# Additive attention masks through the PE: how mask and score matmuls are tiled, grouped and ordered in `scores` and `maps`

A Trainium2 kernel in Tile, reviewed for correctness before it was run.

## The reference

~~~python
import math
import jax, jax.numpy as jnp
from jax import lax
import numpy as np
D_MODEL = 1024
BATCH = 1
SEQ = 256
DEPTH = 2
H_A = 8
D_A = 64
H_I = 4
D_I = 64
TOPK_MAX = 256
H_B = 4
D_B = 64
D_FF = 2816
CONV_W = 3
PLE_DIM = 256
ROPE_THETA = 10000.0
Q_BLOCK = 128
EPS = 1e-6
W_A = H_A * D_A
W_B = H_B * 2 * D_B
N_IN = W_A + D_A + D_A + H_I * D_I + D_I + H_I + 2 * (H_B * 2 * D_B) + W_B + 2 * D_MODEL
kernel_name = 'hybrid_dsa_diffattn_convffn_ple'
def _split_points():
    sizes = [W_A, D_A, D_A, H_I * D_I, D_I, H_I, H_B * 2 * D_B, H_B * 2 * D_B, W_B, D_MODEL, D_MODEL]
    pts, acc = [], 0
    for s in sizes[:-1]:
        acc += s
        pts.append(acc)
    return pts
def rms_norm(x, g):
    xf = x.astype(jnp.float32)
    y = xf * lax.rsqrt(jnp.mean(xf * xf, axis=-1, keepdims=True) + EPS)
    return (y * g.astype(jnp.float32)).astype(x.dtype)
def rope_tables(length, dim):
    inv = 1.0 / (ROPE_THETA ** (jnp.arange(0, dim, 2, dtype=jnp.float32) / dim))
    ang = jnp.arange(length, dtype=jnp.float32)[:, None] * inv[None, :]
    return jnp.cos(ang), jnp.sin(ang)
def apply_rope(x, cos, sin):
    half = x.shape[-1] // 2
    shape = (cos.shape[0],) + (1,) * (x.ndim - 3) + (half,)
    c, s = cos.reshape(shape), sin.reshape(shape)
    xf = x.astype(jnp.float32)
    x1, x2 = xf[..., :half], xf[..., half:]
    return jnp.concatenate([x1 * c - x2 * s, x2 * c + x1 * s], axis=-1).astype(x.dtype)
def gather_rows(t, idx):
    return jax.vmap(lambda tb, ib: tb[ib])(t, idx)
def token_mixers(u, w_in, g_qa, g_ka, g_qb, g_kb, lam_q1, lam_k1, lam_q2, lam_k2,
                 g_subln, w_branch_a, w_branch_b, w_out, lam_init, cos, sin):
    bsz, length, _ = u.shape
    k_top = min(TOPK_MAX, length // 4)
    proj = u @ w_in
    qa, ka, va, qi, ki, wi, qb, kb, vb, gate_a, gate_b = jnp.split(proj, _split_points(), axis=-1)
    qa = apply_rope(rms_norm(qa.reshape(bsz, length, H_A, D_A), g_qa), cos, sin)
    ka = apply_rope(rms_norm(ka, g_ka), cos, sin)
    qi = apply_rope(qi.reshape(bsz, length, H_I, D_I), cos, sin)
    ki = apply_rope(ki, cos, sin)
    wi = wi * (H_I ** -0.5 * D_I ** -0.5)
    qb = apply_rope(rms_norm(qb.reshape(bsz, length, H_B, 2, D_B), g_qb), cos, sin)
    kb = apply_rope(rms_norm(kb.reshape(bsz, length, H_B, 2, D_B), g_kb), cos, sin)
    q1, q2 = qb[..., 0, :], qb[..., 1, :]
    k1, k2 = kb[..., 0, :], kb[..., 1, :]
    vb = vb.reshape(bsz, length, H_B, 2 * D_B)
    lam = (jnp.exp(jnp.sum(lam_q1.astype(jnp.float32) * lam_k1.astype(jnp.float32)))
           - jnp.exp(jnp.sum(lam_q2.astype(jnp.float32) * lam_k2.astype(jnp.float32))) + lam_init)
    scale_a = D_A ** -0.5
    scale_b = D_B ** -0.5
    s_pos = jnp.arange(length)
    def qslice(t, start):
        return lax.dynamic_slice_in_dim(t, start, Q_BLOCK, axis=1)
    def block(start):
        t_pos = start + jnp.arange(Q_BLOCK)
        causal = s_pos[None, :] <= t_pos[:, None]
        rel = jax.nn.relu(jnp.einsum('bthd,bsd->bths', qslice(qi, start), ki).astype(jnp.float32))
        iscore = jnp.einsum('bths,bth->bts', rel, qslice(wi, start).astype(jnp.float32))
        iscore = jnp.where(causal[None], iscore, -jnp.inf)
        _, sel = lax.top_k(iscore, k_top)
        k_sel = gather_rows(ka, sel)
        v_sel = gather_rows(va, sel)
        logit = jnp.einsum('bthd,btkd->bthk', qslice(qa, start), k_sel).astype(jnp.float32) * scale_a
        valid = (sel <= t_pos[None, :, None])[:, :, None, :]
        attn_a = jax.nn.softmax(jnp.where(valid, logit, -jnp.inf), axis=-1)
        o_a = jnp.einsum('bthk,btkd->bthd', attn_a.astype(va.dtype), v_sel)
        s1 = jnp.einsum('bthd,bshd->bhts', qslice(q1, start), k1).astype(jnp.float32) * scale_b
        s2 = jnp.einsum('bthd,bshd->bhts', qslice(q2, start), k2).astype(jnp.float32) * scale_b
        a1 = jax.nn.softmax(jnp.where(causal, s1, -jnp.inf), axis=-1)
        a2 = jax.nn.softmax(jnp.where(causal, s2, -jnp.inf), axis=-1)
        o_b = jnp.einsum('bhts,bshe->bthe', (a1 - lam * a2).astype(vb.dtype), vb)
        return o_a, o_b
    starts = jnp.arange(0, length, Q_BLOCK, dtype=jnp.int32)
    o_a, o_b = lax.map(block, starts)
    o_a = jnp.moveaxis(o_a, 0, 1).reshape(bsz, length, W_A)
    o_b = jnp.moveaxis(o_b, 0, 1).reshape(bsz, length, H_B, 2 * D_B)
    o_b = (rms_norm(o_b, g_subln) * (1.0 - lam_init)).reshape(bsz, length, W_B)
    mix = jax.nn.sigmoid(gate_a) * (o_a @ w_branch_a) + jax.nn.sigmoid(gate_b) * (o_b @ w_branch_b)
    return mix @ w_out
def conv_ffn(u, w_up, conv_w, conv_b, w_down):
    up = u @ w_up
    pad = jnp.pad(up, ((0, 0), (CONV_W - 1, 0), (0, 0)))
    length = up.shape[1]
    conv = conv_b + sum(pad[:, j:j + length] * conv_w[j] for j in range(CONV_W))
    gate, val = jnp.split(conv, 2, axis=-1)
    return (jax.nn.gelu(gate, approximate=True) * val) @ w_down
def setup_inputs(seed: int = 0) -> dict:
    key = jax.random.key(seed)
    ks = jax.random.split(key, 24)
    f32 = jnp.float32
    def nrm(k, shape, scale):
        return jax.random.normal(k, shape, f32) * scale
    def gain(k, shape):
        return 1.0 + 0.05 * jax.random.normal(k, shape, f32)
    return {
        'x': nrm(ks[0], (BATCH, SEQ, D_MODEL), 1.0),
        'p': nrm(ks[1], (DEPTH, BATCH, SEQ, PLE_DIM), 1.0),
        'g_mix_norm': gain(ks[2], (DEPTH, D_MODEL)),
        'w_in': nrm(ks[3], (DEPTH, D_MODEL, N_IN), D_MODEL ** -0.5),
        'g_qa': gain(ks[4], (DEPTH, D_A)),
        'g_ka': gain(ks[5], (DEPTH, D_A)),
        'g_qb': gain(ks[6], (DEPTH, D_B)),
        'g_kb': gain(ks[7], (DEPTH, D_B)),
        'lam_q1': nrm(ks[8], (DEPTH, D_B), 0.1),
        'lam_k1': nrm(ks[9], (DEPTH, D_B), 0.1),
        'lam_q2': nrm(ks[10], (DEPTH, D_B), 0.1),
        'lam_k2': nrm(ks[11], (DEPTH, D_B), 0.1),
        'g_subln': gain(ks[12], (DEPTH, 2 * D_B)),
        'w_branch_a': nrm(ks[13], (DEPTH, W_A, D_MODEL), W_A ** -0.5),
        'w_branch_b': nrm(ks[14], (DEPTH, W_B, D_MODEL), W_B ** -0.5),
        'w_out': nrm(ks[15], (DEPTH, D_MODEL, D_MODEL), D_MODEL ** -0.5),
        'g_ffn_norm': gain(ks[16], (DEPTH, D_MODEL)),
        'w_up': nrm(ks[17], (DEPTH, D_MODEL, 2 * D_FF), D_MODEL ** -0.5),
        'conv_w': nrm(ks[18], (DEPTH, CONV_W, 2 * D_FF), CONV_W ** -0.5),
        'conv_b': nrm(ks[19], (DEPTH, 2 * D_FF), 0.02),
        'w_down': nrm(ks[20], (DEPTH, D_FF, D_MODEL), D_FF ** -0.5),
        'g_ple_norm': gain(ks[21], (DEPTH, D_MODEL)),
        'w_ple_gate': nrm(ks[22], (DEPTH, D_MODEL, D_MODEL), D_MODEL ** -0.5),
        'w_ple_proj': nrm(ks[23], (DEPTH, PLE_DIM, D_MODEL), PLE_DIM ** -0.5),
    }
def reference(x, p, g_mix_norm, w_in, g_qa, g_ka, g_qb, g_kb, lam_q1, lam_k1, lam_q2, lam_k2,
              g_subln, w_branch_a, w_branch_b, w_out, g_ffn_norm, w_up, conv_w, conv_b, w_down,
              g_ple_norm, w_ple_gate, w_ple_proj):
    length = x.shape[1]
    cos, sin = rope_tables(length, D_A)
    h = x
    for i in range(DEPTH):
        lam_init = 0.8 - 0.6 * math.exp(-0.3 * i)
        u = rms_norm(h, g_mix_norm[i])
        h = h + token_mixers(u, w_in[i], g_qa[i], g_ka[i], g_qb[i], g_kb[i], lam_q1[i], lam_k1[i],
                             lam_q2[i], lam_k2[i], g_subln[i], w_branch_a[i], w_branch_b[i], w_out[i],
                             lam_init, cos, sin)
        h = h + conv_ffn(rms_norm(h, g_ffn_norm[i]), w_up[i], conv_w[i], conv_b[i], w_down[i])
        ple_gate = jax.nn.sigmoid(rms_norm(h, g_ple_norm[i]) @ w_ple_gate[i])
        h = h + ple_gate * (p[i].astype(h.dtype) @ w_ple_proj[i])
    return h
_drawn_inputs = setup_inputs
def setup_inputs(seed=0):
    import zlib
    import numpy as np
    out = dict(_drawn_inputs(seed))
    spreads = {}
    factors = {'g_qa': 6.04,
     'g_ka': 5.461,
     'lam_q1': 3.551,
     'lam_k2': 3.165,
     'conv_b': 2.766,
     'g_ple_norm': 4.495}
    for name, (base, spread) in spreads.items():
        noise = np.random.default_rng([zlib.crc32(name.encode()), seed]).standard_normal(out[name].shape)
        drawn = base * np.exp(spread * noise) if base else spread * noise
        out[name] = __import__('jax').numpy.asarray(drawn.astype(out[name].dtype))
    for name, factor in factors.items():
        out[name] = (out[name] * factor).astype(out[name].dtype)
    return out
~~~

## The kernel before

This version failed with a data race:

~~~text
PsumBankConflict: PSUM bank conflict (core 0): PE WRITE(tp_814) and the earlier PE WRITE(tp_814) both use PSUM bank 6, partitions 0-31, and nothing orders them: the earlier instruction is PE instruction #296 and engine PE is only synchronized with PE instructions through #250. PSUM collision: two Tensor Engine matmuls from different row tiles (stationary operands at SBUF partitions 0 and 64, tiling mode 64x128) write the same PSUM bank quadrant (partitions 0-127 and 0-127) without ordering. The PE array runs different row tiles of one tiling mode concurrently; on trn2 this is NRT error 1004 (PSUM_COLLISION) at 4 or more fp32 columns per matmul and silently wrong sums at 1-2 columns. Order the two with a semaphore wait, or put them on different banks. (neuron-cc's scheduler fences such pairs, in a pass concourse does not run; Tile serializes the accesses to each PSUM bank.)
Prior Instruction I-816 :  PE Matmult out=[dt.float32@tp_814_set+128:[[512, 128], [256, 2], [1, 128]]] in=[dt.bfloat16@cmb_126_set:[[128, 64], [0, 2], [1, 128]], dt.bfloat16@identb_124_set:[[128, 64], [1, 128]]] start_tensor_calc=True stop_tensor_calc=False tile_size=(64, 128) tile_position=(0, 0) ldweights=False 
[cut]
~~~

Parts that the change does not touch are left out, as marked.

~~~python
import math
from contextlib import ExitStack
import concourse.bass as bass
import concourse.tile as tile
from concourse import mybir
from concourse.masks import make_identity
from concourse._compat import with_exitstack
F32 = mybir.dt.float32
F32R = mybir.dt.float32r
BF16 = mybir.dt.bfloat16
AF = mybir.ActivationFunctionType
ALU = mybir.AluOpType
AX = mybir.AxisListType
PSUM = bass.MemoryType.PSUM
P = 128
L = 256
D = 1024
DEPTH = 2
DFF = 2816
NF = DFF // P
KD = D // P
TOPK = 64
EPS = 1e-6
NEG = -1.0e30
SENT = -3.0e38
SENT_T = -2.0e38
C_IDX, C_QB, C_KB, C_VB, C_QA, C_G, C_BR, C_OUT, C_PP, C_UP, C_DN, C_PG = (
    0, 4, 8, 12, 16, 20, 36, 44, 52, 54, 98, 120)
NCHUNK = 128
CW = 1024
RAWS, SPLITS, AHEAD = 5, 7, 5
NALL = DEPTH * NCHUNK
N_IDX = 452
NBLK = 18
N_WARM = (7, 2)
HALF = [slice(0, 512), slice(512, D)]
LIMIT_US = 3.5
LAG_US = 0.25
SIDE_US = 2
P_TOPK = 2
MA, MB = 0.9, 0.9
EXP_US = (1.75, 2.2)
BANK_US = 0.9
TAIL_K = 4
T_AT = 1
BEHIND_US = 2
MORE = (1, 2)
TAB_US = 1.8
MID_N = 3
MID_0 = 2
MID_M = 2
MID_P = 2
POOL_0 = 6
NONE = (0.0, 0.0, 0.0)
# ... lines 55 to 57 left out
class Side:
# ... lines 59 to 62 left out
    def room(self, n):
        return all(self.free[(self.taken + j) % 4] <= self.pe for j in range(n))
    def spawn(self, gen, prio=1):
        self.threads.append([prio, gen, 0.0, 0])
# ... lines 67 to 111 left out
def decoder_kernel(ctx: ExitStack, tc: tile.TileContext, x, pT, ws, fc, tb, gf, rope, out):
    nc = tc.nc
    const = ctx.enter_context(tc.tile_pool(name="const", bufs=1))
    wpool = ctx.enter_context(tc.tile_pool(name="wpool", bufs=1))
    blk = ctx.enter_context(tc.tile_pool(name="blk", bufs=NBLK))
    sm = ctx.enter_context(tc.tile_pool(name="sm", bufs=2))
    T2 = dict(tag="t2", bufs=10)
    ps_acc = ctx.enter_context(tc.tile_pool(name="ps_acc", bufs=4, space=PSUM))
    ps_tp = ctx.enter_context(tc.tile_pool(name="ps_tp", bufs=4, space=PSUM))
    ctx.enter_context(tc.manual_schedule())
    side = Side()
    h = const.tile([P, 2, D], F32, name="h")
    xv = x.rearrange("(i p) d -> p i d", p=P)
    fcs = [const.tile([P, 193], F32, name=f"fc{l}") for l in range(DEPTH)]
    nc.scalar.dma_start(fcs[0][:, 0:16], fc[0][:, 0:16])
    warm = sm.tile([P, 1024], BF16, name="warm", **T2)
    nc.vector.memset(warm, 0.0)
    mhalf = const.tile([P, 8], F32, name="mhalf")
    nc.vector.memset(mhalf, -0.5)
    nc.scalar.activation(sm.tile([P, 8], F32, name="pw", bufs=4), mhalf, AF.Copy)
    ident = const.tile([P, P], F32, name="ident")
    make_identity(nc, ident)
    wps = ps_acc.tile([P, 512], F32, name="acc")
    def warm_up(n):
        for _ in range(n):
            nc.tensor.matmul(wps, warm[:, :P], warm[:, :512], start=True, stop=True)
    warm_up(N_WARM[0])
    raws, parts = {}, {}
    nx = {"dma": 0, "hi": 0, "lo": 0, "cur": 0, "held": 0}
    def on_pool(c):
        return C_UP + POOL_0 <= c < C_DN
    def dma_next(step=CW):
        l, c = divmod(nx["dma"], NCHUNK)
        raw = wpool.tile([P, CW], F32, name="raw", bufs=RAWS)
# ... lines 146 to 149 left out
    def split_hi():
        raw = raws[nx["hi"]]
        wh = wpool.tile([P, CW], F32R, name="wh", bufs=SPLITS)
        wl = wpool.tile([P, CW], F32R, name="wl", bufs=SPLITS)
# ... lines 154 to 157 left out
    def split_lo():
        raw = raws.pop(nx["lo"])
        wh, wl = parts[nx["lo"]]
        if on_pool(nx["lo"] % NCHUNK):
            a, b = slice(0, CW // 2 + 2), slice(CW // 2, CW)
            nc.vector.tensor_sub(wl[:, a], raw[:, a], wh[:, a].bitcast(F32))
            nc.gpsimd.tensor_tensor(wl[:, b], raw[:, b], wh[:, b].bitcast(F32), op=ALU.subtract)
# ... lines 165 to 171 left out
    def split_piece(a, n):
        if a == 0:
            parts[nx["hi"]] = (wpool.tile([P, CW], F32R, name="wh", bufs=SPLITS),
                               wpool.tile([P, CW], F32R, name="wl", bufs=SPLITS))
# ... lines 176 to 190 left out
    def chunk(l, c):
        nx["cur"] = nx["held"] = idx = l * NCHUNK + c
        prepare(idx + 1, idx + 1)
        return parts.pop(idx)
    def tick():
        side.tick()
# ... lines 197 to 199 left out
    def stream(l, c0, n=512):
        cur = {}
        def w(q):
# ... lines 203 to 205 left out
            wh, wl = cur[c]
            return wh[:, r * 512:r * 512 + n], wl[:, r * 512:r * 512 + n]
        return w
    for c in range(2):
        nc.sync.dma_start(h[:, :, c * 256:(c + 1) * 256], xv[:, :, c * 256:(c + 1) * 256])
        dma_next(512)
    nc.sync.dma_start(h[:, :, HALF[1]], xv[:, :, HALF[1]])
    tbs = [sm.tile([P, 512], F32, name=f"tbl{l}", **T2) for l in range(1)]
    rp = const.tile([P, 2, 2, 64], F32, name="rp")
# ... lines 215 to 223 left out
    cm = const.tile([P, L], F32, name="cm")
# ... lines 225 to 227 left out
    identb = const.tile([P, P], BF16, name="identb")
    nc.gpsimd.tensor_copy(identb, ident)
    cmb = const.tile([P, P], BF16, name="cmb")
    nc.gpsimd.tensor_copy(cmb, cm[:, P:])
    def rpow(dst, src, mul, add):
        n = src.shape[-1]
        t = sm.tile([P, 8], F32, name="pw", bufs=4)
        nc.gpsimd.tensor_scalar(t[:, :n], src, mul, add, op0=ALU.mult, op1=ALU.add)
        nc.gpsimd.tensor_tensor(dst, t[:, :n], mhalf[:, :n], op=ALU.pow)
    def sq_half(ss, hf, tiles=(0, 1)):
        for i in tiles:
            junk = sm.tile([P, 512], F32, name="junk", **T2)
            nc.scalar.activation(junk, h[:, i, HALF[hf]], AF.Square, scale=1.0 / 32, accum_out=ss[hf][:, i:i + 1])
    def new_ss():
        return [sm.tile([P, 2], F32, name=f"ss{a}") for a in range(2)]
    def rstd(ss, c=slice(0, 2)):
        rs = sm.tile([P, 2], F32, name="rstd", bufs=2)[:, c]
        t = sm.tile([P, 2], F32, name="sst", bufs=2)[:, c]
        nc.gpsimd.tensor_scalar(t, ss[0][:, c], 1.0, EPS, op0=ALU.mult, op1=ALU.add)
        nc.gpsimd.tensor_tensor(t, t, ss[1][:, c], op=ALU.add)
        nc.gpsimd.tensor_tensor(rs, t, mhalf[:, c], op=ALU.pow)
        return rs
    def b4(name, dt=F32):
        return blk.tile([P, 4, L], dt, tag="blk", name=name)
    def tp(shape):
        side.free[side.taken % 4] = side.pe + BANK_US
        side.taken += 1
        return ps_tp.tile(shape, F32, name="tp")
    class HL:
        def __init__(self, name, n=KD):
            self.t = [b4(name, F32R).rearrange("p (k a) t -> p k a t", a=2) for _ in range(n // 2)]
        def hi(self, k):
            return self.t[k // 2][:, k % 2, 0, :]
        def lo(self, k):
            return self.t[k // 2][:, k % 2, 1, :]
        def pair(self, k):
            return self.t[k // 2][:, k % 2, :, :]
        def two(self, k, cols=slice(0, L)):
            return (self.t[k // 2][:, :, a, cols] for a in range(2))
    def split_T2(srcs, hf, k0, scale, x, between=None):
        hi, lo = x.two(4 * hf + k0)
        n = 1 if callable(scale) else 2
        pts = []
        for a in range(0, 2, n):
            pt = tp([P, 2, L])[:, :n, :]
            pts.append(pt)
            for j in range(n):
                for i in range(2):
                    c = (k0 + a + j) * P
                    nc.tensor.transpose(pt[:, j, i * P:(i + 1) * P], srcs[i][:, c:c + P], ident)
        for a in range(0, 2, n):
            s = scale if n == 2 else scale(4 * hf + k0 + a)
# ... lines 280 to 294 left out
    def gemm_a(x, ks, weights, n, evict, mid=None, before_evict=None, outer=0, quiet=False):
        acc = [ps_acc.tile([P, 512], F32, name="acc") for _ in range(2)]
# ... lines 297 to 300 left out
        for s, (q, tiles) in enumerate(steps):
# ... lines 302 to 306 left out
            for i in tiles:
                a, b = x.hi(ks[q])[:, i * P:(i + 1) * P], x.lo(ks[q])[:, i * P:(i + 1) * P]
                o = acc[i][:, :n]
                nc.tensor.matmul(o, a, wh, start=q == 0, stop=False)
                nc.tensor.matmul(o, a, wl, start=False, stop=False)
                nc.tensor.matmul(o, b, wh, start=False, stop=q == nk - 1)
                side.pe += 0.65
                done += 1
# ... lines 315 to 321 left out
    def tables(l, t):
# ... lines 323 to 325 left out
        for gi, nm in enumerate(("qa", "ka", "qb", "kb")):
            rt[nm] = sm.tile([P, 2, 2, 64], F32, name=f"rt_{nm}", bufs=1)
        gsub = sm.tile([P, 1], F32, name="gsub")
        nlam = sm.tile([P, 1], F32, name="nlam")
        env = dict(rt=rt, gsub=gsub, nlam=nlam)
        def work():
# ... lines 332 to 340 left out
            lm = sm.tile([P, 4], F32, name="lm")
            lj = sm.tile([P, 2, 64], F32, name="lj", bufs=1)
# ... lines 343 to 348 left out
            nc.vector.tensor_scalar(nlam, nlam, -lam_init, None, op0=ALU.add)
        return env, work()
    def rope_rows(dst, src, n, tabs, i, dup=False):
        m1 = sm.tile([P, 8, 64], F32, name="m1", **T2)[:, :n, :]
        m2 = sm.tile([P, 8, 64], F32, name="m2", **T2)[:, :n, :]
# ... lines 354 to 358 left out
        if dup:
            nc.vector.tensor_add(dst, m1.broadcast_to([P, 2, 64]), m2.broadcast_to([P, 2, 64]))
        else:
            nc.vector.tensor_add(dst, m1, m2)
    def head_ss(src, n):
        sq = sm.tile([P, 8, 64], F32, name="sq", **T2)[:, :n, :]
        ss = sm.tile([P, 8], F32, name="hss", bufs=3)
        nc.scalar.activation(sq, src, AF.Square)
        nc.vector.reduce_sum(ss[:, :n], sq, axis=AX.X)
        return ss[:, :n]
    def transposed(srcs, nb, dst):
        for b0 in range(0, nb, 2):
            n = min(2, nb - b0)
            pt = tp([P, 2, L])
            for j in range(n):
                for i in range(2):
                    nc.tensor.transpose(pt[:, j, i * P:(i + 1) * P],
                                        srcs[i][:, (b0 + j) * P:(b0 + j + 1) * P], ident)
            nc.scalar.activation(dst[:, b0:b0 + n, :], pt[:, :n, :], AF.Copy)
    u = HL("u")
    ss = new_ss()
    g0 = fcs[0][:, 0:8]
    def begin(k0):
        split_T2([h[:, i, HALF[0]] for i in range(2)], 0, k0, lambda k: g0[:, k:k + 1], u,
                 lambda j: split_piece(j * 512, 512))
    begin(0)
    warm_up(N_WARM[1])
    begin(2)
    env, th = tables(0, tbs[0])
    for l in range(DEPTH):
        f = fcs[l]
        g_mix, g_ple = f[:, 0:8], f[:, 8:16]
        cw = f[:, 16:192].rearrange("p (f c) -> p f c", c=4)
        rt, gsub, nlam = env["rt"], env["gsub"], env["nlam"]
        flags.clear()
        st = {}
        def mid():
            for k0 in (0, 2):
                split_T2([h[:, i, HALF[1]] for i in range(2)], 1, k0, lambda k: g_mix[:, k:k + 1], u)
                if l == 0:
                    prepare(3 + k0 // 2, 3 + k0 // 2)
            if l:
                norm()
        def more():
            prepare(nx["lo"] + MORE[0], nx["lo"] + MORE[1])
        def norm():
            if l == 0:
                side.dve += BEHIND_US
                side.spawn(th, 0)
                sq_half(ss, 0)
            sq_half(ss, 1)
            st["rs"] = rstd(ss)
            st["rsh"] = sm.tile([P, 2], F32, name="rsh")
            nc.gpsimd.tensor_scalar(st["rsh"], st["rs"], 0.5, None, op0=ALU.mult)
        def project(c0, n, name, mid=None):
            pr = [sm.tile([P, 512], F32, name=f"pr{name}", **T2) for _ in range(2)]
            def ev(i, acc):
                nc.scalar.activation(pr[i][:, :n], acc[:, :n], AF.Copy, scale=st["rs"][:, i:i + 1])
            gemm_a(u, range(KD), stream(l, c0, n), n, ev, mid)
            return pr
        kT = sm.tile([P, L], F32, name="kT", bufs=1)
        kiT = sm.tile([P, L], F32, name="kiT", bufs=1)
        va = sm.tile([P, 2, 64], F32, name="va", bufs=1)
        qT, rqs, mask = {}, {}, [None, None]
        def index_side(pi):
            kk, iq, wvs = [], [], []
            for i in range(2):
                v = pi[i]
                nc.scalar.activation(va[:, i, :], v[:, 64:128], AF.Copy)
                kki = sm.tile([P, 4, 64], F32, name="kk")
                rope_rows(kki[:, 0:2, :], v[:, 0:64].unsqueeze(1), 1, rt["ka"], i, dup=True)
                rope_rows(kki[:, 2:4, :], v[:, 384:448].unsqueeze(1), 1, rt["i"], i, dup=True)
                rk = sm.tile([P, 1], F32, name="rk")
                rpow(rk, head_ss(v[:, 0:64].unsqueeze(1), 1), 1.0 / 64, EPS)
                iqi = sm.tile([P, 4, 64], F32, name="iq")
                rope_rows(iqi, v[:, 128:384].rearrange("p (a b) -> p a b", b=64), 4, rt["i"], i)
                nc.scalar.activation(kki[:, 0:2, :], kki[:, 0:2, :], AF.Copy, scale=rk)
                wv = sm.tile([P, 4], F32, name="wv")
                nc.vector.tensor_scalar(wv, v[:, 448:452], 0.0625, None, op0=ALU.mult)
                kk.append(kki.rearrange("p a b -> p (a b)"))
                iq.append(iqi.rearrange("p a b -> p (a b)"))
                wvs.append(wv)
                yield 0.0, 2.8, 0.0
            yield Room(2)
            pt = tp([P, 2, L])
            for j in range(2):
                for i in range(2):
                    nc.tensor.transpose(pt[:, j, i * P:(i + 1) * P], kk[i][:, j * P:(j + 1) * P], ident)
            nc.scalar.activation(kT, pt[:, 0, :], AF.Copy)
            nc.scalar.activation(kiT, pt[:, 1, :], AF.Copy)
            iqT = sm.tile([P, 2, L], F32, name="iqT", **T2)
            transposed(iq, 2, iqT)
            yield 0.9, 0.0, 1.2
            rels = []
            for i in range(2):
                S = P * (i + 1)
                yield Room(2)
                rel = b4("rel")[:, :, :S]
                ps = [tp([P, 2, L]) for _ in range(2)]
                for b in range(2):
                    for r in range(2):
                        nc.tensor.matmul(ps[r][:, b, :S], iqT[r * 64:(r + 1) * 64, b, i * P:(i + 1) * P],
                                         kiT[r * 64:(r + 1) * 64, :S], start=True, stop=True)
                for r in range(2):
                    nc.scalar.activation(rel[:, r:4:2, :], ps[r][:, :, :S], AF.Relu)
                rels.append(rel)
                yield 0.85 * (i + 1), 0.0, 0.9
            side.spawn(select_side(rels, wvs), P_TOPK)
        def select_side(rels, wvs):
            scs = []
            for i in range(2):
                S = P * (i + 1)
                sc = sm.tile([P, L], F32, name="sc")[:, :S]
                nc.vector.scalar_tensor_tensor(sc, rels[i][:, 0, :], wvs[i][:, 0:1], cm[:, 256 - S:],
                                               op0=ALU.mult, op1=ALU.add)
                for hh in range(1, 4):
                    nc.vector.scalar_tensor_tensor(sc, rels[i][:, hh, :], wvs[i][:, hh:hh + 1], sc,
                                                   op0=ALU.mult, op1=ALU.add)
                scs.append(sc)
                yield 0.0, 0.8 + 0.6 * i, 0.0
            m8 = [sm.tile([P, 8], F32, name=f"m8{i}", bufs=1) for i in range(2)]
            for rnd in range(TOPK // 8):
                for i in range(2):
                    nc.vector.max(m8[i], scs[i])
                for i in range(2):
                    nc.vector.match_replace(scs[i], m8[i], scs[i], SENT)
                if rnd % 2:
                    yield 0.0, 2.2, 0.0
            for i in range(2):
                S = P * (i + 1)
                mk = sm.tile([P, L], BF16, name=f"mk{i}", bufs=1)[:, :S]
                if i == 0:
                    nc.vector.tensor_scalar(scs[i], scs[i], SENT_T, NEG, op0=ALU.is_gt, op1=ALU.mult)
                    nc.vector.tensor_add(mk, scs[i], cm[:, P:])
                else:
                    nc.vector.tensor_scalar(mk, scs[i], SENT_T, NEG, op0=ALU.is_gt, op1=ALU.mult)
                mask[i] = mk
            yield 0.0, 0.6, 0.0
            flags.add("mask")
        def heads_side(pr, nm, is_q):
            rows, rq = [], []
            for i in range(2):
                v = pr[i].rearrange("p (a b) -> p a b", b=64)
                q = sm.tile([P, 512], F32, name="qr", **T2)
                q3 = q.rearrange("p (a b) -> p a b", b=64)
                r_ = sm.tile([P, 8], F32, name="rq", bufs=6)
                if is_q:
                    rope_rows(q3, v, 8, rt[nm], i)
                    rpow(r_, head_ss(v, 8), 1.0, 64 * EPS)
                else:
                    rpow(r_, head_ss(v, 8), 1.0 / 64, EPS)
                    rope_rows(q3, v, 8, rt[nm], i)
                    nc.vector.tensor_mul(q3, q3, r_.unsqueeze(2).broadcast_to([P, 8, 64]))
                rows.append(q)
                rq.append(r_.rearrange("p (b r) -> p r b", r=2))
                yield 0.0, (3.4 if nm == "kb" else 2.2), 0.0
            rqs[nm] = rq
            yield Room(2)
            qT[nm] = b4("qT")
            transposed(rows, 4, qT[nm])
            yield 0.9, 0.0, 1.0
            flags.add(nm)
        def scores(qn, product, i, hq, mk):
            S = P * (i + 1)
            n = mk.shape[1]
            mx, nb, sums = (sm.tile([P, 2, 2], F32, name=nm, bufs=4) for nm in ("mx", "nb", "sums"))
            rq = rqs[qn][i][:, :, 2 * hq:2 * hq + 2]
            pe = b4("pe")[:, :, :S]
            pss = [tp([P, 2, L]) for _ in range(2)]
            mk2 = mk.unsqueeze(1).broadcast_to([P, 2, n])
            for a in range(2):
                for r in range(2):
                    rows = slice(64 * (r ^ a), 64 * (r ^ a) + 64)
                    nc.tensor.matmul(pss[r][:, :, S - n:S], identb[rows, :], mk2[rows], start=a == 0, stop=False,
                                     skip_group_check=True)
            for m in range(2):
                for r in range(2):
                    product(pss[r][:, m, :S], 2 * hq + m, r, slice(i * P, (i + 1) * P), S)
            def exps():
                for r in range(2):
                    nc.vector.reduce_max(mx[:, r, :], pss[r][:, :, :S], axis=AX.X)
                nc.vector.scalar_tensor_tensor(nb, mx, -1.0, rq, op0=ALU.mult, op1=ALU.mult)
                for r in range(2):
                    for m in range(2):
                        nc.scalar.activation(pe[:, 2 * m + r, :], pss[r][:, m, :S], AF.Exp,
                                             bias=nb[:, r, m:m + 1], scale=rq[:, r, m:m + 1],
                                             accum_out=sums[:, r, m:m + 1])
                return pe, sums
            return exps
        def maps(ready, qn, product, hq, mk, rest, prio):
            while not ready():
                yield NONE
            yield Room(4)
            todo = [scores(qn, product, i, hq, mk(i)) for i in (1, 0)]
            for i, exps in zip((1, 0), todo):
                side.spawn(rest(hq, i, *exps()), prio)
            yield 2.0, 2.2, 2 * MA + MB, sum(EXP_US)
        def ptrans(src, nh, i):
            nb = i + 1
            n = nh * nb
            dst = blk.tile([P, 8, P], F32, tag="blk", name="pt")
            for a in range(0, n, 4):
                w = min(4, n - a)
                pt = tp([P, 4, P])
                for j in range(w):
                    hh, sb = divmod(a + j, nb)
                    nc.tensor.transpose(pt[:, j, :], src[:, hh, sb * P:(sb + 1) * P], ident)
                nc.scalar.activation(dst[:, a:a + w, :], pt[:, :w, :], AF.Copy)
            return dst
        ob = blk.tile([P, 2, 512], F32, tag="blk", name="ob")
        def product_b(o_, b, r, ts, S):
            rs_ = slice(r * 64, (r + 1) * 64)
            nc.tensor.matmul(o_, qT["qb"][rs_, b, ts], qT["kb"][rs_, b, :S], start=False, stop=True,
                             skip_group_check=True)
        def product_a(o_, b, r, ts, S):
            rs_ = slice(r * 64, (r + 1) * 64)
            nc.tensor.matmul(o_, qT["qa"][rs_, b, ts], kT[rs_, :S], start=False, stop=True, skip_group_check=True)
        def mixer_b(hq, i, pe, sums):
            rcp = sm.tile([P, 2, 2], F32, name="rcp", bufs=4)
            cf = sm.tile([P, 2], F32, name="cf", bufs=4)
            nc.vector.reciprocal(rcp, sums)
            nc.vector.scalar_tensor_tensor(cf, rcp[:, 1, :], nlam, sums[:, 0, :], op0=ALU.mult, op1=ALU.mult)
            for m in range(2):
                nc.vector.scalar_tensor_tensor(pe[:, 2 * m, :], pe[:, 2 * m + 1, :], cf[:, m:m + 1],
                                               pe[:, 2 * m, :], op0=ALU.mult, op1=ALU.add)
            yield 0.0, 0.7 + 0.3 * i, 0.0
            while "vb" not in flags:
                yield NONE
            yield Room(1)
            pt = ptrans(pe[:, 0:4:2, :], 2, i)
            yield 0.25 + 0.25 * i, 0.0, 0.3 + 0.2 * i
            yield Room(1)
            po = tp([P, 4, P])[:, 0:2, :]
            for m in range(2):
                b = 2 * hq + m
                for sb in range(i + 1):
                    nc.tensor.matmul(po[:, m, :], pt[:, m * (i + 1) + sb, :],
                                     vb[sb][:, b * P:(b + 1) * P], start=sb == 0, stop=sb == i)
            sq = sm.tile([P, 2, P], F32, name="osq", **T2)
            ss_ = sm.tile([P, 2], F32, name="oss")
            for m in range(2):
                nc.scalar.activation(sq[:, m, :], po[:, m, :], AF.Square, accum_out=ss_[:, m:m + 1])
            r1 = rcp[:, 0, :]
            for _ in range(2):
                nc.vector.tensor_mul(ss_, ss_, r1)
            ff = sm.tile([P, 2], F32, name="ff")
            rpow(ff, ss_, 1.0 / P, EPS)
            yield 0.4 * (i + 1), 0.5, 1.6
            nc.vector.tensor_mul(ff, ff, r1)
            nc.vector.tensor_mul(ob[:, i, hq * 256:(hq + 1) * 256].rearrange("p (b c) -> p b c", c=P), po,
                                 ff.unsqueeze(2).broadcast_to([P, 2, P]))
            yield 0.0, 0.4, 0.0
            flags.add(("b", hq, i))
        o = {}
        def o_parts():
            if not o:
                o["x"] = HL("o")
            return o["x"]
        def mixer_a(hq, i, pe, sums):
            rcp = sm.tile([P, 2, 2], F32, name="rcp", bufs=4)
            nc.vector.reciprocal(rcp, sums)
            for hh in range(4):
                nc.vector.tensor_scalar(pe[:, hh, :], pe[:, hh, :], rcp[:, hh % 2, hh // 2:hh // 2 + 1], None,
                                        op0=ALU.mult)
            yield 0.0, 0.9 + 0.3 * i, 0.0
            yield Room(i + 1)
            pt = ptrans(pe, 4, i)
            yield 0.5 + 0.5 * i, 0.0, 0.5 + 0.5 * i
            yield Room(1)
            nb = i + 1
            ptv = pt[:, :4 * nb, :].rearrange("p (m r s) t -> p m r s t", r=2, s=nb)
            po = tp([P, 2, L])[:, 0, :].rearrange("p (m t) -> p m t", t=P)
            for sb in range(nb):
                for r in range(2):
                    nc.tensor.matmul(po[r * 64:(r + 1) * 64], va[:, sb, :], ptv[:, :, r, sb, :],
                                     start=sb == 0, stop=sb == i)
            x = o_parts()
            hi, lo = x.two(2 * hq, slice(i * P, (i + 1) * P))
            nc.scalar.activation(hi, po, AF.Copy)
            nc.vector.tensor_sub(lo, po, hi.bitcast(F32))
            yield 0.85 * nb, 0.4, 0.35
            flags.add(("a", hq, i))
        def o_side():
            while not {("b", hq, i) for hq in range(2) for i in range(2)} <= flags:
                yield NONE
            for k0 in (0, 2):
                yield Room(1)
                split_T2([ob[:, 0, :], ob[:, 1, :]], 1, k0, gsub, o_parts())
                yield 0.45, 0.8, 0.3
            flags.add("ob")
        pi = project(C_IDX, N_IDX, "i", {MID_N: mid} if l else {MID_0: mid, 6: norm, 7: more})
        side.spawn(index_side(pi), 0)
        side.spawn(heads_side(project(C_QB, 512, "q"), "qb", True), 0)
        side.spawn(heads_side(project(C_KB, 512, "q"), "kb", False), 0)
        for hq in range(2):
            side.spawn(maps(lambda: {"qb", "kb"} <= flags, "qb", product_b, hq, lambda i: cmb, mixer_b, 1), 1)
        vb = project(C_VB, 512, "v")
        flags.add("vb")
        side.spawn(o_side(), 1)
        side.spawn(heads_side(project(C_QA, 512, "q"), "qa", True), 0)
        for hq in range(2):
            side.spawn(maps(lambda: {"qa", "mask"} <= flags, "qa", product_a, hq, lambda i: mask[i], mixer_a, 1), 1)
        tg = {}
        for g in (1, 0):
            for hf in range(2):
                tg[g, hf] = blk.tile([P, 2, 512], F32, tag="blk", name="tg")
                def ev(i, acc):
                    nc.scalar.activation(tg[g, hf][:, i, :], acc, AF.Tanh, scale=st["rsh"][:, i:i + 1])
                gemm_a(u, range(KD), stream(l, C_G + 8 * (1 - g) + 4 * hf), 512, ev)
        side.until(lambda: "ob" in flags)
        for hf in range(2):
            def ev_b(i, acc):
                t_ = tg[1, hf][:, i, :]
                nc.vector.scalar_tensor_tensor(t_, t_, 1.0, acc, op0=ALU.add, op1=ALU.mult)
                side.work(dve=0.6)
            gemm_a(o["x"], range(4, 8), stream(l, C_BR + 2 * hf), 512, ev_b)
        side.until(lambda: {("a", hq, i) for hq in range(2) for i in range(2)} <= flags)
        px = sm.tile([P, 2, L], F32, name="px", **T2)
        nc.scalar.dma_start(px, pT[l])
        m = HL("m")
        msrc = [[tg[0, hf][:, i, :] for i in range(2)] for hf in range(2)]
        for hf in range(2):
            def ev_a(i, acc):
                t_ = tg[0, hf][:, i, :]
                nc.vector.scalar_tensor_tensor(t_, t_, 1.0, acc, op0=ALU.add, op1=ALU.mult)
                nc.vector.tensor_add(t_, t_, tg[1, hf][:, i, :])
                side.work(dve=1.2)
            if hf:
                side.spawn(split_T_side(msrc[0], 0, 0.5, m, "m0"))
            gemm_a(o["x"], range(4), stream(l, C_BR + 4 + 2 * hf), 512, ev_a)
        side.until(lambda: "m0" in flags)
        ss = new_ss()
        pxs = HL("px", 2)
        u = HL("u")
        gb = blk.tile([P, D], F32, tag="blk", name="gb")
        nc.scalar.dma_start(gb, gf[l])
        un = []
        def ev_n(i, acc):
            nc.vector.tensor_add(h[:, i, HALF[1]], h[:, i, HALF[1]], acc)
            sq_half(ss, 1, (i,))
            rs = rstd(ss, slice(i, i + 1))
            un.append(blk.tile([P, 2, 512], F32, tag="blk", name="un"))
            for hf in range(2):
                nc.vector.scalar_tensor_tensor(un[i][:, hf, :], h[:, i, HALF[hf]], rs, gb[:, HALF[hf]],
                                               op0=ALU.mult, op1=ALU.mult)
        def ffn_T(i, hf):
            for k in (0, 2):
                pt = tp([P, 4, P])[:, 0:2, :]
                for j in range(2):
                    nc.tensor.transpose(pt[:, j, :], un[i][:, hf, (k + j) * P:(k + j + 1) * P], ident)
                hi, lo = u.two(4 * hf + k, slice(i * P, (i + 1) * P))
                nc.scalar.activation(hi, pt, AF.Copy)
                nc.vector.tensor_sub(lo, pt, hi.bitcast(F32))
        for hf in range(2):
            def ev(i, acc):
                nc.vector.tensor_add(h[:, i, HALF[hf]], h[:, i, HALF[hf]], acc)
            def mid_m():
                split_T(msrc[1], 1, 0.5, m)
            if hf:
                pxh, pxl = pxs.two(0)
                nc.scalar.activation(pxh, px, AF.Copy)
                nc.vector.tensor_sub(pxl, px, pxh.bitcast(F32))
                gemm_a(m, range(KD), stream(l, C_OUT + 4), 512, ev_n, {14: lambda: ffn_T(0, 0)}, outer=KD)
            else:
                gemm_a(m, range(KD), stream(l, C_OUT), 512, ev, {MID_M: mid_m})
                sq_half(ss, 0)
        pp = [blk.tile([P, 2, 512], F32, tag="blk", name="pp") for _ in range(2)]
# ... lines 726 to 728 left out
        for hf in range(2):
            gemm_a(pxs, range(2), lambda q: pw(2 * hf + q), 512, lambda i, acc: full.append((hf, i, acc)),
                   {1: lambda: ffn_T(1, 0)} if hf else None, lambda: hf and ffn_T(1, 1), quiet=True)
        for hf, i, acc in full:
            nc.scalar.activation(pp[hf][:, i, :], acc, AF.Copy, scale=0.5)
        gx = []
        made = {}
        def part_products(c, acc, ks):
            wh, wl = (t.rearrange("p (k f) -> p k f", f=P) for t in made[c])
            for k in ks:
                nc.tensor.matmul(acc, wh[:, k, :], u.pair(k), start=k == 0, stop=False)
            for k in ks:
                nc.tensor.matmul(acc[:, 0, :], wl[:, k, :], u.hi(k), start=False, stop=k == KD - 1)
        def products(c):
            if c - C_UP >= 2:
                made[c] = chunk(l, c)
                acc = tp([P, 2, L])
                part_products(c, acc, range(KD))
                return acc
            if c == C_UP:
                cs = (c, c + 1)
# ... lines 750 to 752 left out
                for ks in (range(KD // 2), range(KD // 2, KD)):
                    for c_, acc in zip(cs, accs):
                        part_products(c_, acc, ks)
                made["accs"] = accs
            return made["accs"][c - C_UP]
        def start(acc, w, c, act_too):
            pu = acc[:, 0, :]
            cl = sm.tile([P, L], F32, name="cl", bufs=3)
# ... lines 761 to 764 left out
            def taps():
                for sh in (1, 2):
                    nc.vector.scalar_tensor_tensor(c[:, sh:], pu[:, :L - sh], w[:, 2 - sh:3 - sh], c[:, sh:],
                                                   op0=ALU.mult, op1=ALU.add)
            return taps
        def gated(cc, g):
            hi, lo = g.two(0)
# ... lines 772 to 779 left out
        for fb in range(NF):
            if fb == NF - 4 and not last:
                tbl = sm.tile([P, 512], F32, name="tbl", **T2)
                nc.scalar.dma_start(tbl, tb[l + 1])
            if fb % 2 == 0:
                cc = [sm.tile([P, 2, L], F32, name="cv", **T2) for _ in range(2)]
            for s in range(2):
                acc = products(C_UP + 2 * fb + s)
                j = 2 * (fb % 2) + s
                late = start(acc, cw[:, s * NF + fb, :], cc[s][:, fb % 2, :], steps[j] if j % 2 == 0 else nothing)
# ... lines 790 to 808 left out
        def wdn(c):
            if c not in dn:
                dn[c] = chunk(l, C_DN + c)
            return dn[c]
        def down_side(u):
            split_gen = split_T_side([h[:, i, HALF[0]] for i in range(2)], 0, lambda k: g_ple[:, k:k + 1], u, "d0")
# ... lines 815 to 817 left out
        for hf in range(2):
            acc = [ps_acc.tile([P, 512], F32, name="acc") for _ in range(2)]
            for k in range(NF):
# ... lines 821 to 823 left out
                for i in range(2):
                    a = gx[k // 2].hi(k % 2)[:, i * P:(i + 1) * P]
                    b = gx[k // 2].lo(k % 2)[:, i * P:(i + 1) * P]
                    nc.tensor.matmul(acc[i], a, wh, start=k == 0, stop=False)
                    nc.tensor.matmul(acc[i], a, wl, start=False, stop=False)
                    nc.tensor.matmul(acc[i], b, wh, start=False, stop=k == NF - 1)
                side.pe += 1.3
                if k % 2:
# ... lines 832 to 838 left out
        def mid_p():
# ... lines 840 to 842 left out
            rg["rs"] = sm.tile([P, 2], F32, name="rsg")
            nc.gpsimd.tensor_scalar(rg["rs"], rs, 0.5, None, op0=ALU.mult)
        def gate(i, cols, hf, acc):
# ... lines 846 to 848 left out
            sg = sm.tile([P, 512], F32, name="sg", **T2)[:, :n]
# ... lines 850 to 866 left out
        else:
            pieces = [(i, c, n, ps_acc.tile([P, 512], F32, name="acc")[:, :n])
                      for i, c, n in ((0, 0, 512), (1, 0, 256), (1, 256, 256))]
            def part(piece, ks, cs):
                i, c, n, acc = piece
                for k in ks:
                    a, b = u.hi(k)[:, i * P:(i + 1) * P], u.lo(k)[:, i * P:(i + 1) * P]
                    w0 = k % 2 * 512 + c
                    wh, wl = (w[:, w0:w0 + n] for w in cs[k // 2])
                    nc.tensor.matmul(acc, a, wh, start=k == 0, stop=False)
                    nc.tensor.matmul(acc, a, wl, start=False, stop=False)
                    nc.tensor.matmul(acc, b, wh, start=False, stop=k == KD - 1)
            cs = []
            for k0 in range(0, KD - TAIL_K, 2):
# ... lines 881 to 886 left out
            for piece in pieces:
                part(piece, range(KD - TAIL_K, KD), cs)
                i, c, n, acc = piece
                gate(i, slice(512 + c, 512 + c + n), 1, acc)
def _layout(np, inp):
    def kc(w):
        return w.reshape(w.shape[0] // P, P, w.shape[1])
    def a_chunks(w):
        k, n = w.shape
        w = kc(w).reshape(k // P, P, n // 512, 512).transpose(2, 0, 1, 3)
        w = w.reshape(-1, P, 512)
        return w.reshape(-1, 2, P, 512).transpose(0, 2, 1, 3).reshape(-1, P, CW)
    ws = []
    for l in range(DEPTH):
# ... lines 901 to 933 left out
    rope = rope.reshape(2, P, 2, 64).transpose(1, 0, 2, 3)
    return {"x": inp["x"][0], "pT": pT, "ws": ws, "fc": np.stack(fc), "tb": np.stack(tb), "gf": np.stack(gf), "rope": rope}
def kernel(**inputs):
    import numpy as np
    import concourse.bacc as bacc
    from concourse.bass_utils import run_bass_kernel_spmd
    inp = {k: np.asarray(v) for k, v in inputs.items()}
    nc = bacc.Bacc("TRN2", target_bir_lowering=False, num_devices=1)
    arrays, args = {}, []
    for name, a in _layout(np, inp).items():
        a = np.ascontiguousarray(a)
        arrays[name] = a
        args.append(nc.dram_tensor(name, a.shape, mybir.dt.from_np(a.dtype), kind="ExternalInput").ap())
    out = nc.dram_tensor("out", (L, D), F32, kind="ExternalOutput").ap()
    with tile.TileContext(nc) as tc:
        decoder_kernel(tc, *args, out)
    r = run_bass_kernel_spmd(nc, [arrays], core_ids=[0])
    return r.results[0]["out"].reshape(1, L, D)
~~~

## The change

The attention scores start from an additive mask that the PE writes into PSUM, and the query-key products accumulate on top of it. The change writes each mask with a single full-height identity matmul instead of two half-height ones, so a bank no longer receives matmuls from two different row tiles of one tiling mode. `scores` now returns its products as a closure. `maps` issues the masks of both query blocks first, then all the half-height products, then the exponentials, which keeps matmuls of one array tiling together.

~~~diff
--- before.py
+++ after.py
@@ -525,16 +525,14 @@
             rq = rqs[qn][i][:, :, 2 * hq:2 * hq + 2]
             pe = b4("pe")[:, :, :S]
             pss = [tp([P, 2, L]) for _ in range(2)]
             mk2 = mk.unsqueeze(1).broadcast_to([P, 2, n])
-            for a in range(2):
-                for r in range(2):
-                    rows = slice(64 * (r ^ a), 64 * (r ^ a) + 64)
-                    nc.tensor.matmul(pss[r][:, :, S - n:S], identb[rows, :], mk2[rows], start=a == 0, stop=False,
-                                     skip_group_check=True)
-            for m in range(2):
-                for r in range(2):
-                    product(pss[r][:, m, :S], 2 * hq + m, r, slice(i * P, (i + 1) * P), S)
+            for r in range(2):
+                nc.tensor.matmul(pss[r][:, :, S - n:S], identb, mk2, start=True, stop=False, skip_group_check=True)
+            def products():
+                for m in range(2):
+                    for r in range(2):
+                        product(pss[r][:, m, :S], 2 * hq + m, r, slice(i * P, (i + 1) * P), S)
             def exps():
                 for r in range(2):
                     nc.vector.reduce_max(mx[:, r, :], pss[r][:, :, :S], axis=AX.X)
                 nc.vector.scalar_tensor_tensor(nb, mx, -1.0, rq, op0=ALU.mult, op1=ALU.mult)
@@ -543,15 +541,17 @@
                         nc.scalar.activation(pe[:, 2 * m + r, :], pss[r][:, m, :S], AF.Exp,
                                              bias=nb[:, r, m:m + 1], scale=rq[:, r, m:m + 1],
                                              accum_out=sums[:, r, m:m + 1])
                 return pe, sums
-            return exps
+            return products, exps
         def maps(ready, qn, product, hq, mk, rest, prio):
             while not ready():
                 yield NONE
             yield Room(4)
             todo = [scores(qn, product, i, hq, mk(i)) for i in (1, 0)]
-            for i, exps in zip((1, 0), todo):
+            for products, _ in todo:
+                products()
+            for i, (_, exps) in zip((1, 0), todo):
                 side.spawn(rest(hq, i, *exps()), prio)
             yield 2.0, 2.2, 2 * MA + MB, sum(EXP_US)
         def ptrans(src, nh, i):
             nb = i + 1
~~~

## The check

The check is the build for the chip, then a run in the instruction-level simulator with its race detector on. The run must end, and the outputs must be finite and agree with the reference within bounds. The ways it can end:

A. it passes
B. a data race: two accesses to the same memory (SBUF, PSUM or DRAM) that nothing orders, a PSUM bank conflict among them
C. a semaphore race: a wait that different increments can meet, or an increment or clear that is not ordered with a wait and can change what the wait sees
D. deadlock or hang: instructions wait on each other for ever, whether the build finds the cycle, the simulator stops, or the run times out
E. NaN or inf turns up in an output or on the way
F. wrong values: finite, but they differ from the reference by more than the check allows
G. a read of memory that was never written or still holds another tile's data, or an access out of bounds
H. the build refuses the kernel: no space, an operand or instruction that the hardware rules do not allow, or a check of the builder such as low-precision accumulation
I. the chip stops the program with an error

## The review, before the run

**Row tiles per bank (the old failure).** The earlier code wrote `pss[r]` from `rows = slice(64 * (r ^ a), ...)`, so each bank got stationary operands at partitions 0 and 64 in mode 64x128. Now `nc.tensor.matmul(pss[r][:, :, S - n:S], identb, mk2, start=True, ...)` uses all 128 rows, which is mode 128x128 at row 0.

The later writes to that bank are the two products, m = 0 and 1. Both `product_a` and `product_b` slice `r * 64:(r + 1) * 64`, so from the products bank `pss[0]` sees only row tile 0 and bank `pss[1]` only row tile 64. No bank has two row tiles of one mode during one tile's life.

**Mask against product, r = 1.** A 128x128 matmul at row 0 is followed by a 64x128 matmul at row 64 on the same bank, with only PE order between them. This place deserves the least trust. The tool message and the Trainium skill's page "PSUM — Partial Sum Buffer" both limit the collision to different row tiles of one tiling mode. These are two modes, and the mask occupies every row of the array, so the pair should not be flagged.

**Bank reuse between tiles.** A bank's earlier tile is read by ACT or DVE before its slot is released. The next tile's first write, the mask, waits for that release, so earlier half-height writes such as those in `index_side` are ordered transitively.

**Written bits.** `start=True` clears the bits of the whole bank.
- For `cmb` with i = 1, S = 256 and n = 128, so the mask sets columns 128:256 of each m. The product then overwrites columns 0:128 and accumulates on 128:256.
- For i = 0, S = n = 128, and the read range is fully masked.
- For `mask[1]`, n = 256 and the output is 2 × 256 = 512 fp32, exactly one bank.
- Only one start is issued per bank, before either product. No second start can clear the m = 0 result.
- `reduce_max` and Exp read only `:S`, which the products fully write.

**Slots and deadlock.** `maps` still takes four `tp` tiles after `Room(4)`. First writes come in the same order as before: i = 1 r0, r1, then i = 0 r0, r1. The yields and `tp` calls are unchanged, so the side threads interleave as before.

Putting the i = 0 masks ahead of the i = 1 products adds no cycle, because those masks wait only on readers of older tiles. If an older tile's DVE reader, such as the one for `po` in `mixer_b`, were still to come, the old order would also have jammed at the second block's `reduce_max`. The old version built and ran up to the race.

**PE to DVE/ACT.** `exps()` is called after all products. Each `reduce_max` and Exp depends on its tile's PE writes, and Tile adds those waits.

**Python scoping.** `products` is local to `scores` and to `maps`, so the FFN function `products(c)` is not shadowed elsewhere. The closure captures `i`, `S`, `hq` and `pss` of its own `scores` call, so there is no late binding. `rows` has no remaining use there.

**Operands.** `identb` is [128,128] bf16 and `mk2` is [128,2,n] bf16 with a zero step, of which the old code used half-height slices. The fp32 PSUM output and `skip_group_check=True` are kept.

**Numerics.** An identity times the mask reproduces it exactly. The old version summed two halves, one of them zero. -1e30 or -2e30 plus a score stays finite, and every row keeps its diagonal or a selected entry, so the maximum is real and each sum is positive.

**Other PE writers.** `mixer_a` uses column tiles (`po[r * 64:(r + 1) * 64]`) with K = 128, hence one row tile. `index_side` keeps row tile r on `ps[r]`. GEMMs and transposes are full height.

The residual risk is code past the old stopping point, which that run never reached.

Chances: A 85%, B 6%, C 0.5%, D 2%, E 1%, F 3%, G 1%, H 1%, I 0.5%.

Forecast: A

## The result

The version deadlocked.

~~~text
DeadlockException: Deadlock detected!
Tile tp_5250 (needed by I-5252, InstMatmult from kernel.py::530) is waiting for a slot of tag 'tp' (without tag= or offset=, a tile's tag is its name) of pool 'ps_tp' (bufs=4); all of that tag's slots are held by tp_5181, tp_5241, tp_5242, tp_5249.
Tile raw_5278 (needed by I-5279, InstDMACopy from kernel.py::147) is waiting for a slot of tag 'raw' (without tag= or offset=, a tile's tag is its name) of pool 'wpool' (bufs=5); all of that tag's slots are held by raw_5056, raw_5122, raw_5142, raw_5200, raw_5220.
If the tiles on a line above must be live at the same time, raise bufs= for their tag or give some of them another tag.
  line 948, in kernel: with tile.TileContext(nc) as tc:
~~~

## The repair

A later version passed the same check. Against the failing version:

~~~diff
--- before.py
+++ after.py
@@ -515,19 +515,19 @@
             rqs[nm] = rq
             yield Room(2)
             qT[nm] = b4("qT")
             transposed(rows, 4, qT[nm])
             yield 0.9, 0.0, 1.0
             flags.add(nm)
         def scores(qn, product, i, hq, mk):
             S = P * (i + 1)
             n = mk.shape[1]
-            mx, nb, sums = (sm.tile([P, 2, 2], F32, name=nm, bufs=4) for nm in ("mx", "nb", "sums"))
+            mx, nb, sums = (sm.tile([P, 2, 2], F32, name=nm, bufs=8) for nm in ("mx", "nb", "sums"))
             rq = rqs[qn][i][:, :, 2 * hq:2 * hq + 2]
             pe = b4("pe")[:, :, :S]
             pss = [tp([P, 2, L]) for _ in range(2)]
             mk2 = mk.unsqueeze(1).broadcast_to([P, 2, n])
             for r in range(2):
                 nc.tensor.matmul(pss[r][:, :, S - n:S], identb, mk2, start=True, stop=False, skip_group_check=True)
             def products():
                 for m in range(2):
                     for r in range(2):
@@ -544,21 +544,22 @@
                 return pe, sums
             return products, exps
         def maps(ready, qn, product, hq, mk, rest, prio):
             while not ready():
                 yield NONE
             yield Room(4)
             todo = [scores(qn, product, i, hq, mk(i)) for i in (1, 0)]
             for products, _ in todo:
                 products()
-            for i, (_, exps) in zip((1, 0), todo):
-                side.spawn(rest(hq, i, *exps()), prio)
+            got = [exps() for _, exps in todo]
             yield 2.0, 2.2, 2 * MA + MB, sum(EXP_US)
+            for i, g in zip((1, 0), got):
+                side.spawn(rest(hq, i, *g), prio)
         def ptrans(src, nh, i):
             nb = i + 1
             n = nh * nb
             dst = blk.tile([P, 8, P], F32, tag="blk", name="pt")
             for a in range(0, n, 4):
                 w = min(4, n - a)
                 pt = tp([P, 4, P])
                 for j in range(w):
                     hh, sb = divmod(a + j, nb)
~~~

## Which parts matter

Each of these was run through the same check:

- only the part of the repair at lines 524 to 524 (from `mx, nb, sums = (sm.tile([P, 2, 2], F32, name=nm, bufs=4) for nm in ("m`) of the failing version: deadlocked, as before
- only the part of the repair at lines 553 to 556 (from `for i, (_, exps) in zip((1, 0), todo):`) of the failing version: passed the check

## Why

**Reading the message.** Line 530 is the mask matmul in `scores`. The numbers fit one shared counter over a single `maps` call. The first `scores` call makes its last two tiles, tp_5241 and tp_5242, and its two masks take 5243 and 5244. The second call makes `mx`, `nb`, `sums` and `pe` (5245 to 5248), then tp_5249 and tp_5250, then the masks I-5251 and I-5252.

By `for i in (1, 0)`, the first pair is i = 1 and the second is i = 0. So I-5252 is the last mask of the i = 0 block, and no product lies between the masks.

**The cycle.** I-5252 needs a fourth bank. Three are held by tp_5241, tp_5242 and tp_5249, whose readers come later in the code. In code order I-5252 is followed by the products, then `reduce_max` and Exp from `exps()`. The PE works in order, so the i = 1 products stand behind I-5252 and neither i = 1 bank can be released.

The fourth bank belongs to the older tp_5181. Had all its readers been emitted before I-5252, they would not wait for it, so one must come later. In the printed code that runs beside `maps`, only `po` in `mixer_b` is held across a yield. Its matmuls and Squares come before `yield 0.4 * (i + 1), 0.5, 1.6`, and its last reader, the `tensor_mul` into `ob`, comes after.

A `maps` step that falls into that gap puts this `tensor_mul` on the Vector engine behind its own `reduce_max`. Then I-5252 waits for tp_5181, `tensor_mul` waits behind `reduce_max`, `reduce_max` waits for the products, and the products wait behind I-5252.

**Why the guard did not help.** `yield Room(4)` is presumably answered by `room`, which asks `self.free[...] <= self.pe`, and `tp` sets `side.free` to `side.pe + BANK_US`. That is a time estimate. It does not know whether the last reader has been emitted.

**Why the older order built.** There the i = 1 products preceded the i = 0 masks. `exps()` for i = 1 could finish and return two banks, and the last mask could take one of them. Even two free banks were enough, since both i = 0 tiles could take the returned ones. The change made all four live at once. The older version reached the simulator's race check, so its build found no deadlock.

**The raw line.** raw_5278 has a later number than I-5252. It is most likely stuck behind the same stall. The part that passed leaves `raw` alone.

**The repair.** The lines of `maps` that collect `got`, yield and only then spawn the mixers passed alone. The instructions inside the `maps` step keep their order, since `spawn` only appends a thread. What changes is when the mixers start, and so which `maps` step falls between `po` and its last reader.

This removes the cycle from this schedule but not the hazard. `po` is still held across a yield, the masks still need four banks, and `Room(4)` is still an estimate. The change to `bufs=8` deadlocked alone and was not needed for the pass, so it has nothing to do with this fault.

A structural repair would emit the `tensor_mul` on `po` before the yield, or put each block's products before the next block's masks, which lowers the need from four free banks to two (both not run).

**Not settled.** Most of `Side` is left out, so the exact interleaving is not visible, nor which `mixer_b` call made tp_5181. That it is `po` is deduced from the printed code. The reading also takes `manual_schedule()` to keep each engine in code order.

## On a chip

The build stops, so no program reaches a chip. If the order deduced above were emitted with semaphores, the PE and the Vector engine would wait for each other for ever; the Trainium skill's page "Debugging Trainium Hangs" lists an unsatisfiable set of waits as a cause of hangs, and the order itself rests on the code.

## The review in hindsight

The step that went wrong is: "If an older tile's DVE reader, such as the one for `po` in `mixer_b`, were still to come, the old order would also have jammed at the second block's `reduce_max`." It named the right holder and then dismissed it. It assumed that the last mask could take only the bank of `po`.

In the old order, `exps()` for i = 1 comes before `exps()` for i = 0, and the i = 1 products were already out. The two i = 1 banks come back and the last mask takes one. Counting banks would have shown it: the old order needs two free, the new one four.

The sentence before it, "those masks wait only on readers of older tiles", was where to ask whether such a reader could come later in the code. The yield between `po` and its `tensor_mul` says yes, and the printed `room` only compares estimated times.

The review was right that `tp` calls and yields were unchanged. With the interleaving the same, only the order inside `maps` was left to examine. The findings on row tiles and written bits are not contradicted by the later pass.

## What to carry to other kernels

When a change hoists the first writes of several tiles above the work that lets the earlier ones be released, recount how many slots must be free at once, before and after. Then look for any tile of the same tag whose last reader is emitted after a yield, since it takes a slot from that count. A guard built on estimated times is no proof that a slot is free. A repair that only shifts when threads start can pass while the hazard stays.
